# A change to a kernel

A Trainium2 kernel in Tile for eight cores. Each change is traced through the code before it is run; then its result is given, and at the end why.

## The inputs

From the reference program:

~~~python
D_MODEL = 1024
BATCH = 1
SEQ = 1024
DEPTH = 1
MIX_WIDTH = D_MODEL
POOL_WIDTH = MIX_WIDTH // 2
POOL_WINDOWS = (2, 4, 8, 16)
N_POOL_GROUPS = len(POOL_WINDOWS)
POOL_GROUP_DIM = POOL_WIDTH // N_POOL_GROUPS
ATTN_WIDTH = MIX_WIDTH - POOL_WIDTH
HEAD_DIM = 64
N_Q_HEADS = ATTN_WIDTH // HEAD_DIM
N_KV_HEADS = 2
GQA_GROUP = N_Q_HEADS // N_KV_HEADS
WINDOW = 128
BLOCK = 128
N_BUCKETS = 32
MAX_EXACT = N_BUCKETS // 2
MAX_DISTANCE = 128
IN_WIDTH = POOL_WIDTH + N_Q_HEADS * HEAD_DIM + 2 * N_KV_HEADS * HEAD_DIM
D_FF = -(-(8 * D_MODEL) // (3 * 256)) * 256
EPS = 1e-6
NEG_INF = -1e30
kernel_name = "hybrid_pool_swa_sink_t5bias_block"
_drawn_inputs = setup_float32
def setup_float32(seed: int = 0) -> dict:
    key = jax.random.key(0)
    ks = jax.random.split(key, 16)
    f32 = jnp.float32
    def w(k, shape, fan_in):
        return jax.random.normal(k, shape, f32) * (fan_in ** -0.5)
    def gain(k, shape):
        return 1.0 + 0.05 * jax.random.normal(k, shape, f32)
    return {
        "x": jax.random.normal(ks[0], (BATCH, SEQ, D_MODEL), f32),
        "g_pre_mix": gain(ks[1], (DEPTH, D_MODEL)),
        "w_in": w(ks[2], (DEPTH, D_MODEL, IN_WIDTH), D_MODEL),
        "w_pool": w(ks[3], (DEPTH, N_POOL_GROUPS, POOL_GROUP_DIM, POOL_GROUP_DIM), POOL_GROUP_DIM),
        "pool_scale": 1.0 + 0.1 * jax.random.normal(ks[4], (DEPTH, POOL_WIDTH), f32),
        "rel_bias": 0.5 * jax.random.normal(ks[5], (N_BUCKETS, N_Q_HEADS), f32),
        "sinks": 0.5 * jax.random.normal(ks[6], (DEPTH, N_Q_HEADS), f32),
        "w_out": w(ks[7], (DEPTH, MIX_WIDTH, D_MODEL), MIX_WIDTH),
        "g_post_mix": gain(ks[8], (DEPTH, D_MODEL)),
        "g_pre_ffn": gain(ks[9], (DEPTH, D_MODEL)),
        "w_gate": w(ks[10], (DEPTH, D_MODEL, D_FF), D_MODEL),
        "w_up": w(ks[11], (DEPTH, D_MODEL, D_FF), D_MODEL),
        "w_down": w(ks[12], (DEPTH, D_FF, D_MODEL), D_FF),
        "g_post_ffn": gain(ks[13], (DEPTH, D_MODEL)),
    }
def setup_float32(seed=0):
    import zlib
    import numpy as np
    out = dict(_drawn_inputs(seed))
    spreads = {}
    factors = {'sinks': 8.0}
    for name, (base, spread) in spreads.items():
        noise = np.random.default_rng([zlib.crc32(name.encode()), seed]).standard_normal(out[name].shape)
        drawn = base * np.exp(spread * noise) if base else spread * noise
        out[name] = __import__('jax').numpy.asarray(drawn.astype(out[name].dtype))
    for name, factor in factors.items():
        out[name] = (out[name] * factor).astype(out[name].dtype)
    return out
def setup_inputs():
    return {k: jnp.asarray(v).astype(jnp.bfloat16) for k, v in setup_float32(0).items()}
~~~

## The kernel

This version passes the check below. Lines that stand in the diff are not repeated here, as marked.

~~~python
import math
import ml_dtypes
import numpy as np
import concourse.bass as bass
import concourse.tile as tile
from concourse import mybir
from concourse.libnrt import (
    PhysicalAddress,
    get_dma_mask_from_physical,
    logical_to_physical_core_id,
)
BF = mybir.dt.bfloat16
F32 = mybir.dt.float32
ALU = mybir.AluOpType
ACTF = mybir.ActivationFunctionType
ET = mybir.EngineType
NEG = -1e30
EPS = 1e-6
NF = 11
def input_shard_spec():
    return {
        "w_gate": (None, None, "hbm"),
        "w_up": (None, None, "hbm"),
# ... lines 24 to 75 stand in the diff
        base = arm.logical - rank
        for tgt, o, i in plan(rank):
            phys = logical_to_physical_core_id(base + tgt, arm.node_id_4)
            pa = PhysicalAddress.from_phys(phys)
            mask = get_dma_mask_from_physical(arm.pa.phys, phys)
            cc.remote_dma(o, i, remote_sem=sem, pid=pa.pnc, routing_id=pa.rid,
                          dma_engine_mask=mask)
        if acquire is not None:
            total = 0
            if rank == 0:
                for r in range(8):
                    ps = logical_to_physical_core_id(base + r, arm.node_id_4)
# ... lines 88 to 94 stand in the diff
        return pp.tile([128, 512], F32, name=nm, tag="ps")
    def after(ins_, on):
        tc.add_manual_dep(
            ins_.ins, on.ins.name,
            mybir.DependencyInfo(mybir.DependencyClass.Sync, mybir.DependencyReason.DATA),
            reason="paced load")
    rxm = sb.tile([128, 2, 1024], BF, name="rxm")
    rxf = sb.tile([128, 2, 1024], BF, name="rxf")
    gat = sb.tile([128, 2, 4, 1024], BF, name="gat")
    ids = sb.tile([128, 2, 128], BF, name="ids")
    xt = sb.tile([128, 3, 1024], BF, name="xt")
    wkd = sb.tile([128, 8, 2, 64], BF, name="wkd")
    wv = sb.tile([128, 8, 64], BF, name="wv")
    wq = sb.tile([128, 8, 256], BF, name="wq")
# ... lines 109 to 116 stand in the diff
    pscb = sb.tile([128, 2], BF, name="pscb")
    wpl = sb.tile([128, 2, 128], BF, name="wpl")
    gpm = sb.tile([128, 1024], BF, name="gpm")
    gpf = sb.tile([128, 1024], BF, name="gpf")
    wg = sb.tile([128, 8, 1408], BF, name="wg")
    wup = sb.tile([128, 8, 1408], BF, name="wup")
    wdn = sb.tile([128, NF, 1024], BF, name="wdn")
    wgv = ins["w_gate"][0].rearrange("(c p) n -> p c n", p=128)
    wuv = ins["w_up"][0].rearrange("(c p) n -> p c n", p=128)
# ... lines 126 to 132 stand in the diff
    s_tp, s_sp = s_pid % 2, s_pid // 2
    row0 = nc.sync.snap(s_sp * 256)
# ... lines 135 to 141 stand in the diff
        nc.gpsimd.dma_start(out=wkd[:, :, j, :], in_=win[:, :, bass.ds(p_tp * 64 + 1024, 64)])
# ... lines 143 to 154 stand in the diff
        load(wout[:, 2 * j:2 * j + 2, :],
# ... lines 156 to 166 stand in the diff
            b = min(a + 2, NF)
# ... lines 168 to 202 stand in the diff
    def rstd_of(ms, nm):
        v = wk.tile([128, 1], F32, name=f"v_{nm}", tag="v_rstd", bufs=4)
        r = wk.tile([128, 1], F32, name=f"r_{nm}", tag="r_rstd", bufs=4)
        if len(ms) == 2:
            nc.vector.scalar_tensor_tensor(v[:], ms[0], EPS, ms[1], ALU.add, ALU.add)
        else:
# ... lines 209 to 219 stand in the diff
        return diag
    def tp_pe(src, diag, nm):
        res = []
        for hb in range(2):
            ps = bank(f"tp_{nm}{hb}")
            for c in range(4):
                k = hb * 4 + c
                nc.tensor.matmul(ps[:, c * 128:(c + 1) * 128],
                                 lhsT=src[:, k * 128:(k + 1) * 128], rhs=diag[:],
                                 start=True, stop=True)
            res.append(ps)
        return res
    def tp_ev(res, gsel, dst):
        nc.vector.tensor_tensor(
            dst[:, 0:4, :], res[0][:].rearrange("p (c n) -> p c n", c=4),
            gk[:, gsel, 0:4].unsqueeze(2).to_broadcast([128, 4, 128]), ALU.mult)
        for c in range(4):
            nc.scalar.activation(dst[:, 4 + c, :], res[1][:, c * 128:(c + 1) * 128],
                                 ACTF.Copy, scale=gkf[:, gsel, 4 + c:5 + c])
    hT = sb.tile([128, 8, 384], BF, name="hT")
# ... lines 240 to 246 stand in the diff
    def proj_q(b):
        r0 = 128 + b * 128
        qps = bank(f"qps{b}")
        for hp in range(2):
            for k in range(8):
                nc.tensor.matmul(qps[:, hp * 128:(hp + 1) * 128],
                                 lhsT=wq[:, k, hp * 128:(hp + 1) * 128],
                                 rhs=hT[:, k, r0:r0 + 128], start=(k == 0), stop=(k == 7))
        nc.vector.tensor_scalar_mul(qT[:, :, b * 128:(b + 1) * 128],
                                    qps[:, 0:256].rearrange("p (a n) -> p a n", a=2), 0.125)
    def proj_k(b):
        c0, c1 = (0, 256) if b == 0 else (256, 384)
        kps = bank(f"kps{b}")
        for k in range(8):
            nc.tensor.matmul(kps[:, 0:c1 - c0],
                             lhsT=wkd[:, k, :, :].rearrange("p a n -> p (a n)"),
                             rhs=hT[:, k, c0:c1], start=(k == 0), stop=(k == 7))
        nc.scalar.copy(kT[:, c0:c1], kps[:, 0:c1 - c0])
    def proj_v(b):
        blks = (0, 1) if b == 0 else (2,)
        vps = bank(f"vps{b}")
        for i, t in enumerate(blks):
            for k in range(8):
                nc.tensor.matmul(vps[:, i * 128:(i + 1) * 128].rearrange("p (a n) -> p a n", a=2),
# ... lines 271 to 289 stand in the diff
            for hp in range(2):
                nc.tensor.matmul(res[par][:, hp * 256:(hp + 1) * 256],
                                 lhsT=qT[par * 64:(par + 1) * 64, hp, b * 128:(b + 1) * 128],
# ... lines 293 to 331 stand in the diff
    def attn_pv(b, PT):
        o = bank(f"o{b}")
        for kb in range(2):
            nc.tensor.matmul(o[:], lhsT=vd[:, b + kb, :],
                             rhs=PT[:, kb, :, :].rearrange("p h n -> p (h n)"),
                             start=(kb == 0), stop=(kb == 1))
        ov = o[:].rearrange("p (a h n) -> p a h n", a=2, h=2)
# ... lines 339 to 368 stand in the diff
            nc.tensor.matmul(mp[:, s * 128:(s + 1) * 128], lhsT=wpl[:, s, :], rhs=dT[:, s, :],
                             start=True, stop=True)
        for s in range(2):
            nc.scalar.activation(mixT[:, s, b * 128:(b + 1) * 128], mp[:, s * 128:(s + 1) * 128],
                                 ACTF.Copy, scale=psc[:, s:s + 1])
    msend = sb.tile([128, 2, 1024], BF, name="msend")
    fsend = sb.tile([128, 2, 1024], BF, name="fsend")
    x2b = sb.tile([128, 2, 1024], BF, name="x2b")
    h2T = sb.tile([128, 2, 8, 128], BF, name="h2T")
    aT = sb.tile([128, 2, NF, 128], BF, name="aT")
# ... lines 379 to 397 stand in the diff
                s = slice(hf * 512, (hf + 1) * 512)
# ... lines 399 to 404 stand in the diff
                nc.tensor.matmul(sm[hf][:], lhsT=ident, rhs=rx[:, b, s], start=False, stop=True)
# ... lines 406 to 422 stand in the diff
            nf = min(2, NF - f0)
            ps = pp.tile([128, 2, 2, 128], F32, name=f"gu{b}{f0}", tag="ps")
            for gu, w in ((0, wg), (1, wup)):
                for j in range(nf):
                    for k in range(8):
                        nc.tensor.matmul(ps[:, gu, j, :],
                                         lhsT=w[:, k, (f0 + j) * 128:(f0 + j + 1) * 128],
                                         rhs=h2T[:, b, k, :], start=(k == 0), stop=(k == 7))
            sg = wk.tile([128, 2, 128], F32, name=f"sg{b}{f0}", tag="sg", bufs=3)
            nc.scalar.activation(sg[:, 0:nf, :], ps[:, 0, 0:nf, :], ACTF.Silu)
            nc.vector.tensor_tensor(aT[:, b, f0:f0 + nf, :], sg[:, 0:nf, :], ps[:, 1, 0:nf, :], ALU.mult)
    def ffn_down(b):
        fp = [bank(f"fp{b}{i}") for i in range(2)]
        for hf in range(2):
            s = slice(hf * 512, (hf + 1) * 512)
            for f in range(NF):
                nc.tensor.matmul(fp[hf][:], lhsT=aT[:, b, f, :], rhs=wdn[:, f, s],
                                 start=(f == 0), stop=(f == NF - 1))
            if hf == 0:
                nc.scalar.copy(fsend[:, b, s], fp[hf][:])
            else:
                nc.vector.tensor_copy(fsend[:, b, s], fp[hf][:])
            sem = cc.sems[2 + 2 * b + hf]
            _send(tc, cc, lambda r: [(r ^ 1, rxf[:, b, s], fsend[:, b, s])], sem)
            cc.wait_inc(sem, 16, acquire=[rxf[:, b, s]])
# ... lines 448 to 513 stand in the diff
        ffn_up(1, 6, NF)
        f1 = ffn_down(1)
        fin(1, f1)
~~~

## The check

Each version is built for the chip and then run in the instruction-level simulator with its race detector on. The run must end, and the outputs must be finite and agree with the reference within bounds. A version can fail by a data race, a semaphore race, a deadlock, NaN or inf, wrong values, a read of memory that it has not written, or a refusal by the build. The simulator fills memory that was never written with NaN and refuses most reads of bytes that still belong to an earlier tile. Tile gives a tile its slot at its first write; tiles of one tag take their slots in the order in which the code first writes them, while other ready work may be reordered; a deadlock over slots is found when the kernel is built.

## Change 1, to the kernel above

~~~diff
--- before.py
+++ after.py
@@ -24,52 +24,53 @@
         "w_down": (None, "hbm", None),
     }
 def _bucket_onehot():
-    onehot = np.zeros((32, 384), np.float32)
-    mask = np.full((8, 384), NEG, np.float32)
-    for j in range(128, 256):
-        n = 255 - j
+    onehot = np.zeros((32, 128), np.float32)
+    for n in range(128):
         if n < 16:
             b = n
         else:
             b = min(16 + int(math.log(n / 16.0) / math.log(8.0) * 16.0), 31)
-        onehot[b, j] = 1.0
-        mask[:, j] = 0.0
-    return onehot.astype(ml_dtypes.bfloat16), mask
+        onehot[b, 127 - n] = 1.0
+    return onehot.astype(ml_dtypes.bfloat16)
 def _core_table():
     t = np.zeros((8, 128, 40), np.float32)
     for r in range(8):
+        t[r, :, 3] = NEG if r // 2 == 0 else 3e38
+    return t
+def _band_table():
+    t = np.zeros((8, 128, 2, 2, 2, 128), np.float32)
+    n = np.arange(128)
+    for r in range(8):
         sp, tp = r // 2, r % 2
-        w = [(2, 4), (8, 16)][tp]
-        t[r, :, 0] = float(tp)
-        t[r, :, 1] = 1.0 / w[0]
-        t[r, :, 2] = 1.0 / w[1]
-        t[r, :, 3] = 0.0 if sp == 0 else 1.0
-        for s in range(2):
-            for i in range(16):
-                c = w[s] / min(i + 1, w[s]) if sp == 0 else 1.0
-                t[r, :, 4 + s * 16 + i] = c
-    return t
+        for blk in range(2):
+            first = sp == 0 and blk == 0
+            for s in range(2):
+                w = [(2, 4), (8, 16)][tp][s]
+                cnt = np.minimum(n + 1, w) if first else np.full(128, w)
+                lag = n[None, :] - n[:, None]
+                cur = ((lag >= 0) & (lag < w)) / cnt[None, :] - (lag == 0)
+                prev = np.zeros((128, 128)) if first else ((lag + 128) < w) / cnt[None, :]
+                t[r, :, blk, s, 0, :] = prev
+                t[r, :, blk, s, 1, :] = cur
+    return t.astype(ml_dtypes.bfloat16)
 def kernel(tc, ins, outs):
     nc = tc.nc
     out = outs[0]
-    x = ins["x"]
-    w_in = ins["w_in"]
-    onehot_np, mask_np = _bucket_onehot()
-    c_onehot = nc.inline_tensor(onehot_np, name="c_onehot")
-    c_mask = nc.inline_tensor(mask_np, name="c_mask")
+    c_onehot = nc.inline_tensor(_bucket_onehot(), name="c_onehot")
     c_core = nc.inline_tensor(_core_table(), name="c_core")
+    c_band = nc.inline_tensor(_band_table(), name="c_band")
     c_id = nc.inline_tensor(
         np.stack([np.eye(128), np.eye(128)[::-1]], 1).astype(ml_dtypes.bfloat16),
         name="c_id",
     )
-    d_rb = nc.dram_tensor("d_rb", [8, 768], BF)
+    d_rb = nc.dram_tensor("d_rb", [8, 384], BF)
     with (
         tc.sbuf_pool(name="sb", bufs=1) as sb,
         tc.sbuf_pool(name="wk", bufs=2) as wk,
         tc.psum_pool(name="pp", bufs=8) as pp,
         tc.manual_schedule(),
     ):
-        _kernel(tc, nc, ins, out, sb, wk, pp, c_onehot, c_mask, c_core, c_id, d_rb)
+        _kernel(tc, nc, ins, out, sb, wk, pp, c_onehot, c_core, c_band, c_id, d_rb)
 def _send(tc, cc, plan, sem, acquire=None):
     for arm in tc.SwitchCoreId([ET.Pool], n=512):
         rank = arm.logical % 8
@@ -88,7 +89,7 @@
                     total += bin(get_dma_mask_from_physical(ps, arm.pa.phys)).count("1")
             if total:
                 cc.wait_inc(sem, total, acquire=[acquire])
-def _kernel(tc, nc, ins, out, sb, wk, pp, c_onehot, c_mask, c_core, c_id, d_rb):
+def _kernel(tc, nc, ins, out, sb, wk, pp, c_onehot, c_core, c_band, c_id, d_rb):
     x2d = ins["x"][0]
     win = ins["w_in"][0].rearrange("(c p) n -> p c n", p=128)
     def bank(nm):
@@ -109,8 +110,7 @@
     wu = sb.tile([128, 8, 256], BF, name="wu")
     wout = sb.tile([128, 4, 1024], BF, name="wout")
     relb = sb.tile([32, 8], BF, name="relb")
-    oneh = sb.tile([32, 384], BF, name="oneh")
-    mskr = sb.tile([8, 384], F32, name="mskr")
+    oneh = sb.tile([32, 128], BF, name="oneh")
     gk = sb.tile([128, 2, 8], BF, name="gk")
     ct = sb.tile([128, 40], F32, name="ct")
     snk = sb.tile([128, 4], BF, name="snk")
@@ -126,7 +126,6 @@
     wdv = ins["w_down"][0].rearrange("(c p) n -> p c n", p=128)
     nc.scalar.dma_start(out=relb[:], in_=ins["rel_bias"][:, :])
     nc.scalar.dma_start(out=oneh[:], in_=c_onehot[:])
-    nc.scalar.dma_start(out=mskr[:], in_=c_mask[:])
     nc.scalar.dma_start(out=ids[:], in_=c_id[:])
     nc.scalar.dma_start(out=gk[:, 0, :], in_=ins["g_pre_mix"][0].rearrange("(c p) -> p c", p=128))
     s_pid = nc.sync.partition_id()
@@ -135,7 +134,6 @@
     rowh = nc.sync.snap((s_sp * 256 + 896) % 1024)
     nc.sync.dma_start(out=xt[:, 1, :], in_=x2d[bass.ds(row0, 128), :])
     nc.sync.dma_start(out=xt[:, 0, :], in_=x2d[bass.ds(rowh, 128), :])
-    nc.sync.dma_start(out=wq[:], in_=win[:, :, bass.ds(s_tp * 256 + 512, 256)])
     p_pid = nc.gpsimd.partition_id()
     p_tp = p_pid % 2
     for j in range(2):
@@ -143,12 +141,30 @@
     nc.gpsimd.dma_start(out=wv[:], in_=win[:, :, bass.ds(p_tp * 64 + 1152, 64)])
     nc.gpsimd.dma_start(out=snk[:], in_=ins["sinks"][:, bass.ds(p_tp * 4, 4)].to_broadcast([128, 4]))
     nc.gpsimd.dma_start(out=ct[:], in_=c_core[bass.ds(p_pid, 1), :, :].rearrange("o p n -> (o p) n"))
-    last = [nc.sync.dma_start(out=xt[:, 2, :], in_=x2d[bass.ds(row0 + 128, 128), :])]
+    mhalf = sb.tile([128, 1], F32, name="mhalf")
+    nc.vector.memset(mhalf[:], -0.5)
+    ident, anti = ids[:, 0, :], ids[:, 1, :]
+    warm = sb.tile([128, 1], F32, name="warm")
+    nc.scalar.activation(warm[:], mhalf[:], ACTF.Exp)
+    rps = bank("rps")
+    nc.tensor.matmul(rps[0:8, 0:128], lhsT=relb[:], rhs=oneh[:], start=True, stop=True)
+    rb = sb.tile([8, 384], BF, name="rb")
+    nc.vector.memset(rb[:, 0:128], NEG)
+    nc.vector.memset(rb[:, 256:384], NEG)
+    nc.vector.tensor_copy(rb[:, 128:256], rps[0:8, 0:128])
+    nc.sync.dma_start(out=d_rb[:], in_=rb[:])
+    last = [nc.sync.dma_start(out=wq[:], in_=win[:, :, bass.ds(s_tp * 256 + 512, 256)]),
+            nc.sync.dma_start(out=xt[:, 2, :], in_=x2d[bass.ds(row0 + 128, 128), :])]
+    bias0 = sb.tile([128, 4, 128], BF, name="bias0")
+    bias1 = sb.tile([128, 4, 256], BF, name="bias1")
+    hoff = nc.sync.snap(s_tp * (4 * 384))
+    nc.sync.dma_start(out=bias1[:], in_=bass.AP(d_rb[:].tensor, hoff, [[1, 128], [384, 4], [1, 256]]))
     def load(o, i):
         d = nc.sync.dma_start(out=o, in_=i)
         if len(last) >= 3:
             after(d, last[-3])
         last.append(d)
+        return d
     load(wu[:], win[:, :, bass.ds(s_tp * 256, 256)])
     wo = ins["w_out"][0]
     for j in range(2):
@@ -156,11 +172,12 @@
              wo[bass.ds(s_tp * 256 + 512 * j, 256), :].rearrange("(c p) n -> p c n", p=128))
     load(gpm[:], ins["g_post_mix"][:, :].to_broadcast([128, 1024]))
     ffn_cols = [(a, a + 256 if a < 1280 else 1408) for a in range(0, 1408, 256)]
-    load(wg[:, :, 0:256], wgv[:, :, 0:256])
-    load(wup[:, :, 0:256], wuv[:, :, 0:256])
+    for a, b in ffn_cols[:2]:
+        load(wg[:, :, a:b], wgv[:, :, a:b])
+        load(wup[:, :, a:b], wuv[:, :, a:b])
     def ffn_loads(dep):
         n0 = len(last)
-        for a, b in ffn_cols[1:]:
+        for a, b in ffn_cols[2:]:
             load(wg[:, :, a:b], wgv[:, :, a:b])
             load(wup[:, :, a:b], wuv[:, :, a:b])
         for a in range(0, NF, 2):
@@ -168,35 +185,16 @@
             load(wdn[:, a:b, :], wdv[:, a:b, :])
         load(gpf[:], ins["g_post_ffn"][:, :].to_broadcast([128, 1024]))
         after(last[n0], dep)
-    mhalf = sb.tile([128, 1], F32, name="mhalf")
-    nc.vector.memset(mhalf[:], -0.5)
-    nc.vector.memset(gat[:], 0.0)
-    ident, anti = ids[:, 0, :], ids[:, 1, :]
-    warm = sb.tile([128, 1], F32, name="warm")
-    nc.scalar.activation(warm[:], mhalf[:], ACTF.Exp)
-    rps = bank("rps")
-    nc.tensor.matmul(rps[0:8, 0:384], lhsT=relb[:], rhs=oneh[:], start=True, stop=True)
-    rb = sb.tile([8, 768], BF, name="rb")
-    nc.vector.memset(rb[:, 384:768], NEG)
-    nc.vector.tensor_tensor(rb[:, 0:384], rps[0:8, 0:384], mskr[:], ALU.add)
-    nc.gpsimd.dma_start(out=d_rb[:], in_=rb[:])
     gkf = sb.tile([128, 2, 8], F32, name="gkf")
-    nc.vector.tensor_copy(gkf[:, 0, :], gk[:, 0, :])
-    bias = [sb.tile([128, 4, 256], BF, name=f"bias{b}") for b in range(2)]
-    hoff = nc.gpsimd.snap(p_tp * (4 * 768))
-    moff = nc.gpsimd.snap(p_tp * (4 * 768) + (p_pid < 2) * 384)
-    dt_ = d_rb[:].tensor
-    def skew(off, n):
-        return bass.AP(dt_, off, [[1, 128], [768, 4], [1, n]])
-    def bias_loads():
-        nc.gpsimd.dma_start(out=bias[0][:, :, 0:128], in_=skew(moff, 128))
-        nc.gpsimd.dma_start(out=bias[0][:, :, 128:256], in_=skew(hoff + 128, 128))
+    band = sb.tile([128, 2, 2, 2, 128], BF, name="band")
+    def late_loads():
+        nc.gpsimd.dma_start(
+            out=band[:], in_=c_band[bass.ds(p_pid, 1)].rearrange("o p b s k n -> (o p) b s k n"))
         nc.gpsimd.dma_start(
             out=pscb[:],
             in_=ins["pool_scale"][0].rearrange("(g p) -> p g", p=128)[:, bass.ds(p_tp * 2, 2)])
         nc.gpsimd.dma_start(
             out=wpl[:], in_=ins["w_pool"][0].rearrange("g c d -> c g d")[:, bass.ds(p_tp * 2, 2), :])
-        nc.gpsimd.dma_start(out=bias[1][:], in_=skew(hoff, 256))
         nc.gpsimd.dma_start(out=gk[:, 1, :], in_=ins["g_pre_ffn"][0].rearrange("(c p) -> p c", p=128))
     nsnk = sb.tile([128, 4], F32, name="nsnk")
     psc = sb.tile([128, 2], F32, name="psc")
@@ -209,11 +207,18 @@
             nc.vector.tensor_scalar_add(v[:], ms[0], EPS)
         nc.gpsimd.tensor_tensor(r[:], v[:], mhalf[:], ALU.pow)
         return r
-    def sumsq(ap, n, nm):
-        junk = wk.tile([128, n], BF, name=f"j_{nm}", tag=f"junk{n}")
-        ms = wk.tile([128, 1], F32, name=f"ms_{nm}", tag="ms", bufs=6)
-        nc.scalar.activation(junk[:], ap, ACTF.Square, scale=1.0 / 32.0, accum_out=ms[:])
+    def sumsq(ap, n, nm, eng="act"):
+        junk = wk.tile([128, n], BF, name=f"j_{nm}", tag=f"junk_{eng}{n}")
+        ms = wk.tile([128, 1], F32, name=f"ms_{nm}", tag="ms", bufs=8)
+        if eng == "act":
+            nc.scalar.activation(junk[:], ap, ACTF.Square, scale=1.0 / 32.0, accum_out=ms[:])
+        else:
+            nc.vector.scalar_tensor_tensor(junk[:], ap, 1.0 / 1024.0, ap, ALU.mult, ALU.mult,
+                                           accum_out=ms[:])
         return ms
+    def xnorm(t):
+        ms = [sumsq(xt[:, t, 0:512], 512, f"xa{t}"), sumsq(xt[:, t, 512:1024], 512, f"xb{t}", "dve")]
+        return rstd_of([ms[0][:], ms[1][:]], f"x{t}")
     def mkdiag(r, nm):
         diag = wk.tile([128, 128], BF, name=f"dg_{nm}", tag="diag")
         nc.vector.tensor_scalar_mul(diag[:], ident, r[:])
@@ -240,7 +245,7 @@
     kT = sb.tile([128, 384], BF, name="kT")
     vd = sb.tile([128, 3, 128], BF, name="vd")
     qT = sb.tile([128, 2, 256], BF, name="qT")
-    uT = sb.tile([128, 2, 272], F32, name="uT")
+    uN = sb.tile([128, 3, 256], BF, name="uN")
     mixT = sb.tile([128, 4, 256], BF, name="mixT")
     def hslice(t):
         return hT[:, :, t * 128:(t + 1) * 128]
@@ -271,19 +276,31 @@
                                  lhsT=hT[:, k, t * 128:(t + 1) * 128],
                                  rhs=wv[:, k, :].unsqueeze(1).to_broadcast([128, 2, 64]),
                                  start=(k == 0), stop=(k == 7))
-        t0, n = blks[0], len(blks)
+        return vps
+    def v_ev(b, vps):
+        t0, n = (0, 2) if b == 0 else (2, 1)
         nc.vector.tensor_copy(vd[:, t0:t0 + n, :],
                               vps[:, 0:n * 128].rearrange("p (a n) -> p a n", a=n))
-    def proj_u(b):
-        c0, n, d0 = (112, 144, 0) if b == 0 else (256, 128, 144)
-        ups = bank(f"ups{b}")
+    def proj_u(blks):
+        ups = bank(f"ups{blks[0]}")
+        for i, t in enumerate(blks):
+            for k in range(8):
+                nc.tensor.matmul(ups[:, i * 256:(i + 1) * 256], lhsT=hT[:, k, t * 128:(t + 1) * 128],
+                                 rhs=wu[:, k, :], start=(k == 0), stop=(k == 7))
+        return ups
+    def u_ev(blks, ups):
+        for i, t in enumerate(blks):
+            nc.vector.tensor_copy(uN[:, t, :], ups[:, i * 256:(i + 1) * 256])
+    def band_mm(b):
+        bp = bank(f"bp{b}")
         for s in range(2):
-            for k in range(8):
-                nc.tensor.matmul(ups[:, s * n:(s + 1) * n], lhsT=wu[:, k, s * 128:(s + 1) * 128],
-                                 rhs=hT[:, k, c0:c0 + n], start=(k == 0), stop=(k == 7))
-        nc.vector.tensor_copy(uT[:, :, d0:d0 + n], ups[:, 0:2 * n].rearrange("p (a n) -> p a n", a=2))
-        if b == 0:
-            nc.vector.tensor_scalar_mul(uT[:, :, 0:16], uT[:, :, 0:16], ct[:, 3:4])
+            for kind in range(2):
+                nc.tensor.matmul(bp[:, s * 128:(s + 1) * 128],
+                                 lhsT=uN[:, b + kind, s * 128:(s + 1) * 128],
+                                 rhs=band[:, b, s, kind, :], start=(kind == 0), stop=(kind == 1))
+        dT = wk.tile([128, 2, 128], BF, name=f"dT{b}", tag="dT")
+        nc.vector.tensor_copy(dT[:], bp[:, 0:256].rearrange("p (s n) -> p s n", s=2))
+        return dT
     def scores(b):
         res = [bank(f"sps{b}{par}") for par in range(2)]
         for par in range(2):
@@ -293,39 +310,53 @@
                                  rhs=kT[par * 64:(par + 1) * 64, b * 128:b * 128 + 256],
                                  start=(hp == 0), stop=False)
         for par in range(2):
-            nc.tensor.matmul(res[par][:].rearrange("p (a n) -> p a n", a=2), lhsT=anti,
-                             rhs=bias[b][:, par::2, :], start=False, stop=True)
+            v = res[par][:].rearrange("p (a n) -> p a n", a=2)
+            if b == 0:
+                nc.tensor.matmul(v[:, :, 0:128], lhsT=anti, rhs=bias0[:, par::2, :],
+                                 start=False, stop=False)
+                nc.tensor.matmul(v[:, :, 128:256], lhsT=anti, rhs=bias1[:, par::2, 128:256],
+                                 start=False, stop=True)
+            else:
+                nc.tensor.matmul(v, lhsT=anti, rhs=bias1[:, par::2, :], start=False, stop=True)
         return res
-    def softmax(b, S):
-        P = wk.tile([128, 4, 256], BF, name=f"P{b}", tag="P")
-        m = wk.tile([128, 2, 2], F32, name=f"m{b}", tag="m")
-        nm = wk.tile([128, 2, 2], F32, name=f"nm{b}", tag="nm")
-        es = wk.tile([128, 2, 4], F32, name=f"es{b}", tag="es")
-        rs = wk.tile([128, 4], F32, name=f"rs{b}", tag="rs")
-        nsv = nsnk[:].rearrange("p (h a) -> p a h", a=2)
-        for par in range(2):
-            sl = S[par][:].rearrange("p (a n) -> p a n", a=2)
-            nc.vector.reduce_max(m[:, par, :], sl, axis=mybir.AxisListType.X)
-            nc.vector.scalar_tensor_tensor(nm[:, par, :], m[:, par, :], -1.0, nsv[:, par, :],
-                                           ALU.mult, ALU.min)
-            for hp in range(2):
-                nc.scalar.activation(P[:, 2 * par + hp, :], S[par][:, hp * 256:(hp + 1) * 256],
-                                     ACTF.Exp, bias=nm[:, par, hp:hp + 1],
-                                     accum_out=rs[:, 2 * par + hp:2 * par + hp + 1])
-        nc.vector.tensor_sub(es[:, 0, :].rearrange("p (a h) -> p a h", a=2), nm[:], nsv)
-        nc.scalar.activation(es[:, 1, :], es[:, 0, :], ACTF.Exp)
-        return P, es, rs
-    def softmax_fin(P, es, rs):
+    nsv = nsnk[:].rearrange("p (h a) -> p a h", a=2)
+    class SM:
+        pass
+    def sm_new(b, S):
+        o = SM()
+        o.b, o.S = b, S
+        o.P = wk.tile([128, 4, 256], BF, name=f"P{b}", tag="P")
+        o.m = wk.tile([128, 2, 2], F32, name=f"m{b}", tag="m")
+        o.nm = wk.tile([128, 2, 2], F32, name=f"nm{b}", tag="nm")
+        o.es = wk.tile([128, 2, 4], F32, name=f"es{b}", tag="es")
+        o.rs = wk.tile([128, 4], F32, name=f"rs{b}", tag="rs")
+        return o
+    def sm_max(o, par):
+        sl = o.S[par][:].rearrange("p (a n) -> p a n", a=2)
+        nc.vector.reduce_max(o.m[:, par, :], sl, axis=mybir.AxisListType.X)
+        nc.vector.scalar_tensor_tensor(o.nm[:, par, :], o.m[:, par, :], -1.0, nsv[:, par, :],
+                                       ALU.mult, ALU.min)
+        if par == 1:
+            nc.vector.tensor_sub(o.es[:, 0, :].rearrange("p (a h) -> p a h", a=2), o.nm[:], nsv)
+    def sm_exp(o, par):
+        for hp in range(2):
+            nc.scalar.activation(o.P[:, 2 * par + hp, :], o.S[par][:, hp * 256:(hp + 1) * 256],
+                                 ACTF.Exp, bias=o.nm[:, par, hp:hp + 1],
+                                 accum_out=o.rs[:, 2 * par + hp:2 * par + hp + 1])
+        if par == 1:
+            nc.scalar.activation(o.es[:, 1, :], o.es[:, 0, :], ACTF.Exp)
+    def sm_fin(o):
+        P, es, rs = o.P, o.es, o.rs
         nc.vector.tensor_add(rs[:], rs[:], es[:, 1, :])
         nc.vector.reciprocal(rs[:], rs[:])
         for i in range(4):
             nc.vector.tensor_scalar_mul(P[:, i, :], P[:, i, :], rs[:, i:i + 1])
     def attn_pt(b, P):
-        PT = wk.tile([128, 2, 4, 128], BF, name=f"PT{b}", tag="PT")
         pt = pp.tile([128, 4, 2, 128], BF, name=f"ptp{b}", tag="ps")
         for i in range(4):
             for kb in range(2):
                 nc.tensor.transpose(pt[:, i, kb, :], P[:, i, kb * 128:(kb + 1) * 128], ident)
+        PT = wk.tile([128, 2, 4, 128], BF, name=f"PT{b}", tag="PT")
         nc.vector.tensor_copy(PT[:, :, 0:2, :].rearrange("p k h n -> p h k n"), pt[:, 0:2, :, :])
         nc.scalar.copy(PT[:, :, 2:4, :].rearrange("p k h n -> p h k n"), pt[:, 2:4, :, :])
         return PT
@@ -339,30 +370,6 @@
         bs = slice(b * 128, (b + 1) * 128)
         nc.scalar.copy(mixT[0:64, 2:4, bs], ov[0:64, 0, :, :])
         nc.vector.tensor_copy(mixT[64:128, 2:4, bs], ov[64:128, 1, :, :])
-    def pool_pre(b):
-        U = uT[:, :, b * 128:b * 128 + 144]
-        al = ct[:, 0:1]
-        s2 = wk.tile([128, 2, 144], F32, name=f"s2{b}", tag="s2")
-        s4 = wk.tile([128, 2, 144], F32, name=f"s4{b}", tag="s4")
-        s8 = wk.tile([128, 2, 144], F32, name=f"s8{b}", tag="s8")
-        dT = wk.tile([128, 2, 128], BF, name=f"dT{b}", tag="dT")
-        nc.vector.tensor_add(s2[:, :, 1:144], U[:, :, 1:144], U[:, :, 0:143])
-        nc.vector.tensor_add(s4[:, 1, 3:144], s2[:, 1, 3:144], s2[:, 1, 1:142])
-        nc.vector.scalar_tensor_tensor(s4[:, 0, 12:144], s2[:, 0, 10:142], al, s2[:, 0, 12:144],
-                                       ALU.mult, ALU.add)
-        nc.vector.scalar_tensor_tensor(s8[:, 0, 16:144], s4[:, 0, 12:140], al, s4[:, 0, 16:144],
-                                       ALU.mult, ALU.add)
-        nc.vector.scalar_tensor_tensor(s8[:, 1, 8:144], s4[:, 1, 4:140], al, s4[:, 1, 8:144],
-                                       ALU.mult, ALU.add)
-        nc.vector.scalar_tensor_tensor(s2[:, 1, 16:144], s8[:, 1, 8:136], al, s8[:, 1, 16:144],
-                                       ALU.mult, ALU.add)
-        fin = [s8[:, 0, :], s2[:, 1, :]]
-        for s in range(2):
-            if b == 0:
-                nc.vector.tensor_mul(fin[s][:, 16:32], fin[s][:, 16:32], ct[:, 4 + 16 * s:20 + 16 * s])
-            nc.vector.scalar_tensor_tensor(dT[:, s, :], fin[s][:, 16:144], ct[:, 1 + s:2 + s],
-                                           U[:, s, 16:144], ALU.mult, ALU.subtract)
-        return dT
     def pool_mm(b, dT):
         mp = bank(f"mp{b}")
         for s in range(2):
@@ -379,19 +386,22 @@
     outb = sb.tile([128, 2, 1024], BF, name="outb")
     def outproj(b):
         mx = [bank(f"mx{b}{i}") for i in range(2)]
-        for kc in range(4):
+        for i, kc in enumerate((0, 1, 2, 3)):
             for hf in range(2):
                 nc.tensor.matmul(mx[hf][:], lhsT=mixT[:, kc, b * 128:(b + 1) * 128],
                                  rhs=wout[:, kc, hf * 512:(hf + 1) * 512],
-                                 start=(kc == 0), stop=(kc == 3))
+                                 start=(i == 0), stop=(i == 3))
         nc.scalar.copy(msend[:, b, 0:512], mx[0][:])
         e = nc.vector.tensor_copy(msend[:, b, 512:1024], mx[1][:])
         _send(tc, cc, lambda r: [(r ^ 1, rxm[:, b, :], msend[:, b, :])], cc.sems[b])
         cc.wait_inc(cc.sems[b], 16, acquire=[rxm[:, b, :]])
         return mx, e
-    def post(b, ps, own, rx, g, res, dst, nm, on_pe=True):
-        fg = wk.tile([128, 1024], F32, name=f"fg_{nm}", tag="fg_post", bufs=2)
-        ms = []
+    class Post:
+        pass
+    def post_sum(b, ps, own, rx, g, nm, on_pe=True):
+        o = Post()
+        o.nm, o.b = nm, b
+        o.fg = wk.tile([128, 1024], F32, name=f"fg_{nm}", tag="fg_post", bufs=2)
         if on_pe:
             sm = [bank(f"sum_{nm}{i}") for i in range(2)]
             for hf in range(2):
@@ -399,6 +409,7 @@
                 nc.tensor.matmul(sm[hf][:], lhsT=ident, rhs=own[:, b, s], start=True, stop=False)
         else:
             sm = [wk.tile([128, 512], F32, name=f"sum_{nm}{i}", tag="sum_post") for i in range(2)]
+        ms = []
         for hf in range(2):
             s = slice(hf * 512, (hf + 1) * 512)
             if on_pe:
@@ -406,17 +417,23 @@
             else:
                 nc.vector.tensor_tensor(sm[hf][:], ps[hf][:], rx[:, b, s], ALU.add)
             ms.append(sumsq(sm[hf][:], 512, f"{nm}{hf}"))
-            nc.vector.tensor_tensor(fg[:, s], sm[hf][:], g[:, s], ALU.mult)
-        r = rstd_of([ms[0][:], ms[1][:]], nm)
+            nc.vector.tensor_tensor(o.fg[:, s], sm[hf][:], g[:, s], ALU.mult)
+        o.r = rstd_of([ms[0][:], ms[1][:]], nm)
+        return o
+    def post_res(o, res, dst):
         for hf in range(2):
             s = slice(hf * 512, (hf + 1) * 512)
-            nc.vector.scalar_tensor_tensor(dst[:, b, s], fg[:, s], r[:], res[:, s], ALU.mult, ALU.add)
-    def mid_a(b, mx):
-        post(b, mx, msend, rxm, gpm, xt[:, 1 + b, :], x2b, f"m{b}")
-        ms = [sumsq(x2b[:, b, i * 512:(i + 1) * 512], 512, f"y{b}{i}") for i in range(2)]
+            nc.vector.scalar_tensor_tensor(dst[:, o.b, s], o.fg[:, s], o.r[:], res[:, s],
+                                           ALU.mult, ALU.add)
+    def mid_sum(b, mx):
+        return post_sum(b, mx, msend, rxm, gpm, f"m{b}")
+    def mid_res(b, o):
+        post_res(o, xt[:, 1 + b, :], x2b)
+        ms = [sumsq(x2b[:, b, 0:512], 512, f"y{b}0"),
+              sumsq(x2b[:, b, 512:1024], 512, f"y{b}1", "dve")]
         r = rstd_of([ms[0][:], ms[1][:]], f"y{b}")
         return mkdiag(r, f"y{b}")
-    def mid_b(b, dg):
+    def mid_tp(b, dg):
         tp_ev(tp_pe(x2b[:, b, :], dg, f"y{b}"), 1, h2T[:, b, :, :])
     def ffn_up(b, lo, hi):
         for f0 in range(lo, hi, 2):
@@ -448,66 +465,85 @@
         return fp
     outv = out[0].rearrange("(s b p) d -> p b s d", b=2, p=128)
     def fin(b, fp):
-        post(b, fp, fsend, rxf, gpf, x2b[:, b, :], outb, f"o{b}", on_pe=(b == 1))
+        o = post_sum(b, fp, fsend, rxf, gpf, f"o{b}", on_pe=(b == 1))
+        post_res(o, x2b[:, b, :], outb)
         def plan(r):
             sp, tp = r // 2, r % 2
             s = slice(tp * 512, (tp + 1) * 512)
             return [(0, gat[:, b, sp, s], outb[:, b, s])]
         _send(tc, cc, plan, cc.sems[6 + b], acquire=gat[:, b, :, :])
         nc.sync.dma_start(out=outv[:, b], in_=gat[:, b, :, :])
+    r1 = xnorm(1)
+    nc.vector.tensor_copy(gkf[:, 0, :], gk[:, 0, :])
+    d1 = mkdiag(r1, "x1")
+    t1 = tp_pe(xt[:, 1, :], d1, "x1")
+    r0 = xnorm(0)
+    tp_ev(t1, 0, hslice(1))
+    d0 = mkdiag(r0, "x0")
+    t0 = tp_pe(xt[:, 0, :], d0, "x0")
+    tp_ev(t0, 0, hslice(0))
+    r2 = xnorm(2)
+    nc.vector.tensor_scalar_mul(nsnk[:], snk[:], -1.0)
+    nc.vector.tensor_scalar_min(bias0[:], bias1[:, :, 0:128], ct[:, 3:4])
+    late_loads()
+    nc.gpsimd.memset(gat[:].bitcast(F32), 0.0)
     with tc.collective(
         replica_groups=[list(range(8))],
         shared_outs=[rxm[:], rxf[:], gat[:]],
         sems=8,
     ) as cc:
-        r1 = rstd_of([sumsq(xt[:, 1, :], 1024, "x1")[:]], "x1")
-        d1 = mkdiag(r1, "x1")
-        r0 = rstd_of([sumsq(xt[:, 0, :], 1024, "x0")[:]], "x0")
-        d0 = mkdiag(r0, "x0")
-        bias_loads()
-        t1 = tp_pe(xt[:, 1, :], d1, "x1")
-        tp_ev(t1, 0, hslice(1))
-        t0 = tp_pe(xt[:, 0, :], d0, "x0")
-        tp_ev(t0, 0, hslice(0))
-        nc.vector.tensor_scalar_mul(nsnk[:], snk[:], -1.0)
         proj_q(0)
         proj_k(0)
-        r2 = rstd_of([sumsq(xt[:, 2, :], 1024, "x2")[:]], "x2")
         S0 = scores(0)
+        s0 = sm_new(0, S0)
+        sm_max(s0, 0)
+        sm_exp(s0, 0)
+        sm_max(s0, 1)
+        sm_exp(s0, 1)
+        v0 = proj_v(0)
+        v_ev(0, v0)
+        u0 = proj_u((0, 1))
+        sm_fin(s0)
         d2 = mkdiag(r2, "x2")
-        sm0 = softmax(0, S0)
-        proj_v(0)
-        proj_u(0)
+        u_ev((0, 1), u0)
         t2 = tp_pe(xt[:, 2, :], d2, "x2")
-        softmax_fin(*sm0)
-        dT0 = pool_pre(0)
+        PT0 = attn_pt(0, s0.P)
+        dT0 = band_mm(0)
         nc.vector.tensor_copy(psc[:], pscb[:])
+        attn_pv(0, PT0)
+        pool_mm(0, dT0)
         nc.vector.tensor_copy(gkf[:, 1, :], gk[:, 1, :])
-        pool_mm(0, dT0)
-        PT0 = attn_pt(0, sm0[0])
         tp_ev(t2, 0, hslice(2))
-        attn_pv(0, PT0)
+        m0, e0 = outproj(0)
+        ffn_loads(e0)
         proj_q(1)
         proj_k(1)
-        m0, e0 = outproj(0)
-        ffn_loads(e0)
         S1 = scores(1)
-        sm1 = softmax(1, S1)
+        s1 = sm_new(1, S1)
+        sm_max(s1, 0)
+        p0 = mid_sum(0, m0)
+        sm_exp(s1, 0)
+        sm_max(s1, 1)
+        v1 = proj_v(1)
+        u1 = proj_u((2,))
+        dy0 = mid_res(0, p0)
+        sm_exp(s1, 1)
         nc.scalar.activation(warm[:], mhalf[:], ACTF.Silu)
-        proj_v(1)
-        proj_u(1)
-        softmax_fin(*sm1)
-        dT1 = pool_pre(1)
-        dy0 = mid_a(0, m0)
+        v_ev(1, v1)
+        u_ev((2,), u1)
+        sm_fin(s1)
+        mid_tp(0, dy0)
+        PT1 = attn_pt(1, s1.P)
+        dT1 = band_mm(1)
+        attn_pv(1, PT1)
         pool_mm(1, dT1)
-        PT1 = attn_pt(1, sm1[0])
-        attn_pv(1, PT1)
-        mid_b(0, dy0)
+        ffn_up(0, 0, 2)
         m1, e1 = outproj(1)
-        ffn_up(0, 0, 6)
-        dy1 = mid_a(1, m1)
-        ffn_up(0, 6, NF)
-        mid_b(1, dy1)
+        ffn_up(0, 2, 8)
+        p1 = mid_sum(1, m1)
+        dy1 = mid_res(1, p1)
+        ffn_up(0, 8, NF)
+        mid_tp(1, dy1)
         f0 = ffn_down(0)
         ffn_up(1, 0, 6)
         fin(0, f0)
~~~

### Trace

1. Hunks in order.
 - Tables: `onehot` becomes [32,128], the mask table goes, `_core_table` keeps column 3, `_band_table` is new as [8,128,2,2,2,128], and `d_rb` becomes [8,384].
 - Loads: `wq` moves behind the `d_rb` write. `bias1` is read on the sync queue. `last` starts with two entries, and `ffn_cols` splits at 2.
 - `late_loads` brings in `band`, `pscb`, `wpl` and `gk[:, 1]`.
 - `sumsq` gains a DVE form, tags `junk_act512` and `junk_dve512`, and `ms` at 8 slots.
 - `uN`, `band_mm` and `u_ev` replace `uT` and `pool_pre`.
 - `scores` splits the bias matmul for b=0. Softmax is cut into `sm_*`, and `post` into `post_sum` and `post_res`.
 - The main sequence is reordered, and the `gat` memset goes to Pool with a bitcast.

2. Bias row. `onehot[b, 127 - n]` is copied to `rb[:, 128:256]`, so distance n sits at column 255-n, where the old table had it. The two memsets cover 0:128 and 256:384, so all 384 columns are written before the DMA. The skewed read reaches p+n = 127+255 = 382. With tp=1 and head 3 the last element is 7*384+382 = 3070, under 3072. `anti` makes row i read column 127-i+n, which is distance 128+i-n. That is correct for the query at position 128+i.

3. Is the `bias1` read ordered after the `d_rb` write? Both are on the sync queue, and the Trainium skill's DMA page says two DMAs on one queue are not ordered for data; a completion wait is needed. The read is traced after the write and names the same DRAM tensor through `d_rb[:].tensor`, so Tile's access history supplies the wait. The removed pair used the same form from Pool; only the queue differs. Sync stalls on `rb`, which needs DVE, PE and the scalar-queue loads of `relb` and `oneh`. None of those needs a later sync load, so no cycle forms.

4. `bias0` is the minimum of `bias1[:, :, 0:128]` and `ct[:, 3:4]`. Cores 0 and 1 hold NEG, which masks the previous block. The others hold 3e38, finite in fp32 and above every bias, so values pass unchanged. `ct` is loaded on Pool earlier in the code. The 3e38 never enters a matmul.

5. Accumulation in `scores(0)`. hp=0 starts and clears the bank; hp=1 finds clear bits in columns 256:512 and overwrites. Then `v[:, :, 0:128]` and `v[:, :, 128:256]` each add once. Columns 0:128 end with `stop=False`: is that a fault? The PSUM page states that the last flag has no observable effect, and every bit there is set, so the sum is complete. Whether the builder tracks the flag is not shown.

6. Pooling. `uN[:, t, :]` holds tokens on partitions, so K is the token, M the channel and N the output token. For w=4 and column n=1, `prev` takes k with 1-k+128 < 4, thus k=126 and 127; `cur` takes k=0 and 1. That is four tokens at 1/4, minus the token itself. In the first block of sp=0, `cnt` is min(n+1, w) and `prev` is zero against finite halo data. b=0 uses t=0,1 and b=1 uses t=1,2. Coefficients such as -15/16 are exact in bf16, 1/3 is rounded slightly, and u is now bf16. These errors are of the same size as the bf16 `dT` rounding.

7. `proj_u((0, 1))` fills 2*256 fp32 = one bank exactly. In `band_mm` group s=0 closes before s=1 clears the bits, and the s=0 data stays. `band` is 2 KiB per partition, contiguous on both sides.

8. PSUM slots, numbering tiles with eight slots: rps 0; t1 1,2; t0 3,4; qps0 5; kps0 6; S0 7,8; vps0 9; ups0 10; t2 11,12; ptp0 13; bp0 14; o0 15; mp0 16; mx0 17,18. Tile 15 needs S0's first bank, whose last reader `sm_exp(s0, 0)` is earlier. Tile 17 needs vps0, already copied by `v_ev`. Next: qps1 19 needs a free bank, and ptp0's copies precede it. No slot cycle.

9. SBUF tags. `diag` rotates d1, d0, d2, y0, y1: each reuse follows the transposing matmuls of its predecessor. `r_rstd` at 4: r2 is read by `mkdiag` before y0 or m1 reuse it. `fg_post`, `P`, `dT` and `PT` have two users each before reuse.

10. `sumsq` on DVE forms x*(1/1024)*x and accumulates into fp32 `ms`; the ACT half squares x/32, the same quantity. Both inputs are one AP, so they start in one quadrant. The elementwise output is bf16, the accumulator fp32. The Trainium skill does not say which operation folds this instruction's accumulator; a sum is taken as its meaning.

11. First reads. `gkf[:, 0]` is copied before `tp_ev(t1...)`. `nsnk` is written before `sm_max`, although its view `nsv` is made earlier. `psc` follows `late_loads`. `ffn_cols[2:]` plus the first two cover 0:1408. `last[-3]` is first used at length 3, valid. `es` is subtracted after both halves of `nm`.

12. `gat` memset: 8192 bf16 become 4096 fp32 zeros, the same bytes, on Pool into SBUF. It stands before `tc.collective`, which lists `gat[:]` as shared, as the DVE memset did. Pool later blocks at `cc.wait_inc(cc.sems[0]...)`; the partner's send needs `outproj(0)`, and every pow feeding that comes before. No cross-core cycle appears.

13. Weighing. No printed line yields a fault. The riskiest new access is the `bias1` read of `d_rb`, closed by the traced write `nc.sync.dma_start(out=d_rb[:], in_=rb[:])` on the same tensor. Residual doubt lies with builder acceptance of `accum_out`, the bitcast and the 5-D `band` load. The forecast is a pass.

Verdict before the run: it passes the check (chance of passing: 80 in 100).

### Result

The version passed the check.

## Why change 1 passed

A near version read memory that it had not written, or went out of bounds:

~~~text
concourse.bass_interp.WorkerFailure: Worker process crashed during simulation: 1 (exit code 1), 2 (exit code 1), 3 (exit code 1), 4 (exit code 1), 5 (exit code 1), 6 (exit code 1), 7 (exit code 1), 8 (exit code 1)
Worker 1 raised RuntimeError: Attempt to read data for sbuf tensor gkf_166 (id: 33) accessed memory that's uninitialized
(The other workers' errors are in this exception's `raised`, and on stderr.)
~~~

From that version to this one:

~~~diff
--- before.py
+++ after.py
@@ -475,4 +475,5 @@
         nc.sync.dma_start(out=outv[:, b], in_=gat[:, b, :, :])
     r1 = xnorm(1)
+    nc.vector.tensor_copy(gkf[:, 0, :], gk[:, 0, :])
     d1 = mkdiag(r1, "x1")
     t1 = tp_pe(xt[:, 1, :], d1, "x1")
~~~

The easiest place to break is the moved copy `nc.vector.tensor_copy(gkf[:, 0, :], gk[:, 0, :])`. It used to stand directly under the `gkf` tile, and this change removes it there. `tp_ev` takes the gain in two forms. Its Vector half reads `gk[:, gsel, 0:4]`, which the DMA fills. Its Scalar half reads `scale=gkf[:, gsel, 4 + c:5 + c]`, which only the copy fills.

The passing version puts the copy between `r1 = xnorm(1)` and `d1 = mkdiag(r1, "x1")`, ahead of `tp_ev(t1, 0, hslice(1))`. Tile orders the Scalar read after this traced write.

The near version differs by that one line. All eight workers crashed, and worker 1's message names `gkf_166` as uninitialized. The likely first reader is the Scalar activation in `tp_ev(t1, ...)`; the message does not name the instruction. The later copy into `gkf[:, 1, :]` fills the other half only.

The deciding rule comes from the check: memory never written counts as NaN, and a version can fail by a read of it. A tile's declaration writes nothing, and order between engines cannot supply missing bytes. Other tiles whose writes this change moves or rewrites have their writers too: `rb` is filled over all 384 columns, `bias1` precedes `bias0`, and `nsnk` precedes `sm_max`.

On a chip. No chip run of this version is shown, and a pass in the simulator leaves that open.

The trace in hindsight. The forecast was right. Step 11 decided it: "`gkf[:, 0]` is copied before `tp_ev(t1...)`". Step 13 ranked the `d_rb` read as riskier.

Step 9 is false in "r2 is read by `mkdiag` before y0 or m1 reuse it". The order is x1, x0, x2, m0, y0, m1, y1, so with four slots y0 takes x1's, m1 takes x0's and y1 takes r2's.

Step 12 is false in "Pool later blocks at `cc.wait_inc(cc.sems[0]...)`". By default that call executes nothing and holds no engine; this core's later accesses to the acquired buffer wait.

The pass settles the doubts about `accum_out`, the bitcast, the `band` load and the `stop=False` matmul for this check. Step 3 took Tile's DRAM tracking through the raw AP as given; the race detector reported nothing.

To carry over. When a change moves setup code out of a tile's declaration site into a reordered main sequence, check for each half of that tile that its one writer is still present and stands before the first reader, here the Scalar `scale=` operand.
